# A change to a kernel

A Trainium2 kernel in raw Bass. Each change is traced through the code before it is run; then its result is given, and at the end why.

## The inputs

From the reference program:

~~~python
D_MODEL = 1024
BATCH = 1
SEQ = 2048
DEPTH = 1
DEC_BATCH = 8
DEC_SEQ = 4
PAST_LEN = 16384
PAGE_SIZE = 128
HG_WIDTH = D_MODEL // 2
HG_DK = 128
HG_DV = 128
HG_HEADS = HG_WIDTH // HG_DK
HG_CHUNK = 64
CM_WIDTH = D_MODEL - HG_WIDTH
CM_GROUPS = 4
CM_GROUP_DIM = CM_WIDTH // CM_GROUPS
CM_CHUNK = 128
IN_WIDTH = 4 * HG_WIDTH + 2 * CM_WIDTH
N_MEM = 256
X_HEADS = 4
X_HEAD_DIM = D_MODEL // X_HEADS
D_FF = 4 * D_MODEL
EPS = 1e-6
kernel_name = "hybrid_hgrn2_gmlp_memxattn_step"
_drawn_inputs = setup_inputs
def setup_inputs(seed: int = 0) -> dict:
    key = jax.random.key(seed)
    ks = jax.random.split(key, 32)
    def nrm(k, shape, scale):
        return jax.random.normal(k, shape, jnp.float32) * scale
    def gain(k, shape):
        return 1.0 + 0.02 * jax.random.normal(k, shape, jnp.float32)
    return {
        "x_prompt": nrm(ks[0], (BATCH, SEQ, D_MODEL), 1.0),
        "x_sample": nrm(ks[1], (DEC_BATCH, DEC_SEQ, D_MODEL), 1.0),
        "mem_prompt": nrm(ks[2], (BATCH, N_MEM, D_MODEL), 1.0),
        "state_hgrn": nrm(ks[3], (DEPTH, DEC_BATCH, HG_HEADS, HG_DK, HG_DV), 0.3),
        "cache_mem_k": nrm(ks[4], (DEPTH, DEC_BATCH, N_MEM, X_HEADS, X_HEAD_DIM), 1.0),
        "cache_mem_v": nrm(ks[5], (DEPTH, DEC_BATCH, N_MEM, X_HEADS, X_HEAD_DIM), 1.0),
        "lb_param": nrm(ks[6], (DEPTH + 1, HG_WIDTH), 0.5),
        "g_mix": gain(ks[7], (DEPTH, D_MODEL)),
        "w_in": nrm(ks[8], (DEPTH, D_MODEL, IN_WIDTH), D_MODEL ** -0.5),
        "hg_norm_g": gain(ks[9], (DEPTH, HG_WIDTH)),
        "ln_v_g": gain(ks[10], (DEPTH, CM_WIDTH)),
        "ln_v_b": nrm(ks[11], (DEPTH, CM_WIDTH), 0.02),
        "w_s": nrm(ks[12], (DEPTH, CM_GROUPS, CM_CHUNK, CM_CHUNK), CM_CHUNK ** -0.5),
        "b_s": gain(ks[13], (DEPTH, CM_GROUPS, CM_CHUNK)),
        "w_out": nrm(ks[14], (DEPTH, D_MODEL, D_MODEL), D_MODEL ** -0.5),
        "g_cross": gain(ks[15], (DEPTH, D_MODEL)),
        "g_mem": gain(ks[16], (DEPTH, D_MODEL)),
        "w_cq": nrm(ks[17], (DEPTH, D_MODEL, D_MODEL), D_MODEL ** -0.5),
        "w_ck": nrm(ks[18], (DEPTH, D_MODEL, D_MODEL), D_MODEL ** -0.5),
        "w_cv": nrm(ks[19], (DEPTH, D_MODEL, D_MODEL), D_MODEL ** -0.5),
        "w_co": nrm(ks[20], (DEPTH, D_MODEL, D_MODEL), D_MODEL ** -0.5),
        "g_mlp": gain(ks[21], (DEPTH, D_MODEL)),
        "w_up": nrm(ks[22], (DEPTH, D_MODEL, D_FF), D_MODEL ** -0.5),
        "w_down": nrm(ks[23], (DEPTH, D_FF, D_MODEL), D_FF ** -0.5),
        "g_final": gain(ks[24], (D_MODEL,)),
    }
def setup_inputs(seed=0):
    import zlib
    import numpy as np
    out = dict(_drawn_inputs(seed))
    spreads = {}
    factors = {'hg_norm_g': 8.0,
     'ln_v_g': 7.622,
     'ln_v_b': 7.611,
     'b_s': 6.128,
     'g_cross': 8.0,
     'g_mem': 2.848,
     'g_mlp': 3.258,
     'g_final': 8.174}
    for name, (base, spread) in spreads.items():
        noise = np.random.default_rng([zlib.crc32(name.encode()), seed]).standard_normal(out[name].shape)
        drawn = base * np.exp(spread * noise) if base else spread * noise
        out[name] = __import__('jax').numpy.asarray(drawn.astype(out[name].dtype))
    for name, factor in factors.items():
        out[name] = (out[name] * factor).astype(out[name].dtype)
    return out
~~~

## The kernel

This version passes the check below. Parts that the changes do not touch are left out, as marked.

~~~python
import concourse.bass as bass
from concourse import mybir
from contextlib import ExitStack
F32 = mybir.dt.float32
F32R = mybir.dt.float32r
ACT = mybir.ActivationFunctionType
ALU = mybir.AluOpType
AX = mybir.AxisListType
P = 128
D = 1024
KD = D // P
SEQ = 2048
# ... lines 13 to 15 left out
HG = 512
H = 4
# ... lines 18 to 21 left out
DB, DS = 8, 4
NS = DB * DS
EPS = 1e-6
# ... lines 25 to 27 left out
GROUP = 32
# ... lines 29 to 39 left out
SLV = 3
KV = 3
S_WEIGHTS = ([("zqf", "w_in", 0, 0), ("zig", "w_in", 0, D), ("zuv", "w_in", 0, 2 * D), ("wo", "w_out", 0, 0),
              ("cq", "w_cq", 0, 0), ("co", "w_co", 0, 0)]
             + [(f"up{j}", "w_up", 0, j * D) for j in range(4)] + [(f"dn{j}", "w_down", j * D, 0) for j in range(4)])
S_ORDER = [name for name, *_ in S_WEIGHTS]
# ... lines 46 to 65 left out
        self.sem, self.step, self.prime = sem, step, prime
# ... lines 67 to 76 left out
    def next(self):
        self.n += 1
        return self.n
# ... lines 80 to 92 left out
    for i, job in enumerate(mlp):
        if not last and job in (("dn", 6, 1), ("dn", 7, 1)):
# ... lines 95 to 120 left out
    def did(self, name):
        assert self.names[self.n] == name, (self.names[self.n], name)
        self.n += 1
        return self.sem
# ... lines 125 to 139 left out
def program(nc, I, O):
    jobs = Jobs()
    ctx = ExitStack()
    def sb(name, shape, dt=F32, stack=ctx):
        return stack.enter_context(nc.sbuf_tensor(name, shape, dt))
# ... lines 145 to 149 left out
    with ctx:
# ... lines 151 to 160 left out
        ident = sb("ident", [P, P])
# ... lines 162 to 164 left out
        hgg_row = sb("hgg_row", [P, HG])
# ... lines 166 to 170 left out
        gain = sb("gain", [P, D])
# ... lines 172 to 174 left out
        y0 = sb("y0", [P, 37])
        yt = sb("yt", [P, 37])
        rstd = sb("rstd", [P, 37])
# ... lines 178 to 184 stand in the diff
        a_lo = sb("a_lo", [P, KD, BT], F32R)
        with ExitStack() as z:
            sb("below_xs0", [P, 2 * D], F32, z)
            xs0 = sb("xs0", [NS, D], F32, z)
            xns0 = sb("xns0", [NS, D], F32, z)
        with ExitStack() as z:
            x = sb("x", [P, TT, D], F32, z)
        with ExitStack() as z:
# ... lines 193 to 198 left out
        with ExitStack() as z:
# ... lines 200 to 210 left out
            stats = sb("stats", [P, TT, 6], F32, z)
# ... lines 212 to 231 left out
        with ExitStack() as z:
# ... lines 233 to 237 left out
            wq = sb("wq", [P, 4, D], F32, z)
            sb("mem_nx", [P, 2, D], F32, z)
            wt_hi = [sb(f"wt_hi{i}", [P, KD, P], F32R, z) for i in range(2)]
            wt_lo = [sb(f"wt_lo{i}", [P, KD, P], F32R, z) for i in range(2)]
            mem_raw = [sb(f"mem_raw{i}", [P, 4, 512], F32, z) for i in range(2)]
            ws_raw = sb("ws_raw", [P, H, P], F32, z)
            lbp = sb("lbp", [P, 2, H], F32, z)
# ... lines 245 to 261 stand in the diff
            q_s = sb("q_s", [NS, D], F32, z)
            ca = sb("ca", [P, NM], F32, z)
            relu_s = [sb(f"relu_s{i}", [NS, 512], F32, z) for i in range(2)]
        with ExitStack() as z:
            sb("below_kts", [P, 10 * D], F32, z)
            kts = [sb(f"kts{i}", [P, KD, NM], F32, z) for i in range(2)]
        with ExitStack() as z:
# ... lines 269 to 275 stand in the diff
            below = sb("below_w_s", [P, 16936], F32, z)
            with ExitStack() as y:
                w_s = [sb(f"w_s{i}", [P, 4, D], F32, y) for i in range(2)]
# ... lines 279 to 289 stand in the diff
            with ExitStack() as y:
                sb("below_s_all", [P, 4 * D], F32, y)
                s_all = sb("s_all", [P, DB, NM], F32, y)
# ... lines 293 to 350 left out
        act_sem, dve_sem = sem("act_chain"), sem("dve_chain")
        s_consts_in, xs0_in, xs_in, gain_s_in, s0_in, vn_out, s_out_done = (
            sem(n) for n in ("s_consts_in", "xs0_in", "xs_in", "gain_s_in", "s0_in", "vn_out", "s_out_done"))
        w_s_in = [sem(f"w_s_in{i}") for i in range(2)]
        kv_in = [sem(f"kv_in{i}") for i in range(KV)]
        pe_s, act_s, dve_s = (Steps(sem(n), names) for n, names in (
            ("pe_steps", PE_STEPS), ("act_steps", ACT_STEPS), ("dve_steps", DVE_STEPS)))
        def step(name):
            steps, = (x for x in (pe_s, act_s, dve_s) if name in x.names)
            return steps.sem, steps.names.index(name) + 1
        def own_columns(m):
            return m[:, :, :, 0:DS]
        def of_request(m, k, b):
            return m[:, k].rearrange("p b s -> p (b s)")[:, b * NS:b * NS + NS]
# ... lines 365 to 367 left out
        SQ = slice(0, NS)
        def keys_part(ps, part):
            return ps[:, 2 * part:2 * part + 2, :].rearrange("p a (i m) -> p (a i) m", m=NM)
        def kv_loads(kind, r):
# ... lines 372 to 377 stand in the diff
        def done(pos, job):
            _, _, _, last, n = jobs.of[pos, job]
            if weight_tiles(job):
# ... lines 381 to 420 left out
        def feature_tiles(ps, width=P):
# ... lines 422 to 425 left out
        def _(sp):
# ... lines 427 to 477 left out
            def load_group(g):
                if g >= 3:
                    sp.wait_ge(mem_lo.sem, mem_lo.at(pos, g - 3 if g < 5 else g - 2))
                if g < 8:
                    r0, c0 = (g % 2) * 512, (g % 4 // 2) * 512
                    w = I["w_ck" if g < 4 else "w_cv"][0][r0:r0 + 512, c0:c0 + 512].rearrange("(k p) c -> p k c", p=P)
                    dst = raw_tiles(g)[:]
                else:
                    w = I["w_co"][0][(g - 8) * XD:(g - 7) * XD, :].rearrange("(k p) c -> p k c", p=P)
                    dst = raw_tiles(g)[:].rearrange("p (k a) c -> p k (a c)", k=2)
# ... lines 488 to 571 left out
            def load_product(name):
                _, w, row, col = S_WEIGHTS[S_ORDER.index(name)]
                for i in range(2):
                    sp.dma_start(w_s[i][:], I[w][0][row + 512 * i:row + 512 * i + 512, col:col + D].rearrange(
# ... lines 576 to 579 left out
                             ).then_inc(kv_in[b], 16)
            def load_gain_s(name):
                sp.dma_start(gain_s[:], I[name][0:1, :].broadcast_to([NS, D])).then_inc(gain_s_in, 16)
# ... lines 583 to 591 stand in the diff
                            sp.dma_start(w4[rows, g, :], I["w_s"][0, g, 0:DS, 0:DS].rearrange("t s -> s t")
                                         ).then_inc(s_consts_in, 16)
                        sp.dma_start(b4[rows, :], I["b_s"][0, :, 0:DS].rearrange("g t -> t g")
                                     ).then_inc(s_consts_in, 16)
                load_product("zqf")
            def sample_loads(pos, e):
                if pos == "first":
                    if e in (1, 2):
                        sp.wait_ge(*step(("zqf", "zig")[e - 1]))
                        load_product(("zig", "zuv")[e - 1])
                    if e == 3:
                        sp.wait_ge(*step("zuv"))
                        sp.dma_start(s0[:], I["state_hgrn"][0].rearrange("b h k v -> k b h v")).then_inc(s0_in, 16)
# ... lines 605 to 681 left out
        def _(pe):
# ... lines 683 to 736 left out
            def to_columns(name, ps, tiles):
                for i, t in enumerate(tiles):
                    m = nc.tensor.transpose(ps[:, i * NS:i * NS + NS], t, ident[0:NS, 0:NS])
                m.then_inc(pe_s.did(name), 1)
            def tiles_of(t, n=KD):
                return [t[:, k * P:k * P + P] for k in range(n)]
# ... lines 743 to 801 left out
            def within_chunk(pos, u):
# ... lines 803 to 807 left out
                for j in range(2):
                    keys, queries = kq[:, 0, c, 2 * p + j], kq[:, 1, c, 2 * p + j]
                    for l in range(LEVELS):
# ... lines 811 to 813 left out
                        for g in range(P // GROUP):
                            own = slice(g * GROUP, g * GROUP + GROUP)
                            if l < GROUP_LEVELS:
                                to = ps[own, 3, (2 * l + j) * GROUP:(2 * l + j + 1) * GROUP]
                                q = queries[:, own]
                                if l:
                                    to, q = (t.rearrange("p (n w) -> p n w", w=w)[:, :, w // 2:] for t in (to, q))
                            else:
# ... lines 822 to 824 left out
                                to, q = ps[own, 2, j * P + right.start:j * P + right.stop], queries[:, right]
# ... lines 826 to 935 left out
            def sample_products(pos, e, point):
# ... lines 937 to 944 left out
                def product(name, src=xt):
                    for i in range(2):
                        pe.wait_ge(w_s_in[i], 16 * (S_ORDER.index(name) + 1))
                    for k in range(KD):
                        for c in range(2):
                            rows = slice((2 * (k % 2) + c) * NS, (2 * (k % 2) + c + 1) * NS)
                            m = nc.tensor.matmul(ps[rows, 0, :], src[:, k, :], w_s[k // 4][:, k % 4, c * 512:c * 512 + 512],
                                                 start=(k < 2), stop=(k >= KD - 2))
                    m.then_inc(pe_s.did(name), 1)
                def keys_transposed(r):
                    b, n = kv_loads("k", r)
                    pe.wait_ge(kv_in[b], 16 * n)
                    for k in range(KD):
                        for t in range(MT):
                            m = nc.tensor.transpose(ps[:, k // 2, (k % 2) * NM + t * P:(k % 2) * NM + t * P + P],
# ... lines 960 to 970 stand in the diff
                        b, n = kv_loads("v", r)
                        pe.wait_ge(kv_in[b], 16 * n)
# ... lines 973 to 980 left out
                if (pos, e, point) == ("first", 1, "b"):
                    pe.wait_ge(*step("zfq"))
                    to_columns("zt", ps[:, 1, :], tiles_of(zfq[:, 0, :], H) + tiles_of(zfq[:, 1, :], H))
                if (pos, e, point) == ("first", 2, "a"):
                    product("zig")
                if (pos, e, point) == ("first", 2, "b"):
                    pe.wait_ge(*step("scaled"))
# ... lines 988 to 1010 stand in the diff
                        m = nc.tensor.matmul(ps[SQ, 1, g * P:g * P + P], ws_s[:, g].rearrange("p b t -> p (b t)"),
                                             vn_s[:, g * P:g * P + P], start=True, stop=True)
                    m.then_inc(pe_s.did("mix"), 1)
                if (pos, e, point) == ("first", 5, "a"):
                    pe.wait_ge(*step("kd_rows"))
                    pe.wait_ge(*step("vm"))
                    states(0)
                if (pos, e, point) == ("first", 5, "b"):
                    pe.wait_ge(*step("new0"))
# ... lines 1020 to 1026 stand in the diff
                if (pos, e, point) == ("second", 1, "b"):
                    pe.wait_ge(*step("xn2"))
                    to_columns("n2", ps[:, 1, :], tiles_of(xns))
# ... lines 1030 to 1035 left out
                if pos == "second" and 3 <= e <= 6:
# ... lines 1037 to 1043 left out
                    if point == "c":
# ... lines 1045 to 1047 left out
                        for i in range(2):
                            for k in (0, 2, 4, 6, 1, 3, 5, 7):
                                rows = slice(k // 2 * NS, k // 2 * NS + NS)
# ... lines 1051 to 1076 left out
                if (pos, e) in ups:
# ... lines 1078 to 1081 left out
                    if point == "b":
                        pe.wait_ge(*step(f"sq{j}"))
# ... lines 1084 to 1090 left out
        def _(act):
            link = Links(act_sem)
            tables = nc.scalar.preload_act_table_set
            def rsqrt(pos, tag, n):
                tables("natural_log_exp_and_others")
                act.wait_ge(var_ready.sem, var_ready.at(pos, tag))
                c = slice(stat(tag), stat(tag) + n)
                nc.scalar.activation(lnv[:, c], var[:, c], ACT.Ln).then_inc(act_sem, 1)
                act.wait_ge(act_sem, link.next())
                nc.scalar.activation(y0[:, c], lnv[:, c], ACT.Exp, scale=-0.5).then_inc(rstd0_ready.sem, 1)
            def squares(tag, tiles, junk):
# ... lines 1102 to 1113 stand in the diff
                nc.scalar.activation(dst, src, ACT.Copy, scale=scale).then_inc(hi_ready.sem, 1)
            def n1_squares(pos, p):
                t = 2 * p
# ... lines 1117 to 1125 left out
            def split_hi(g):
# ... lines 1127 to 1129 left out
                nc.scalar.copy(ring_half(g)[:, :, 0, :], raw_tiles(g)[:]).then_inc(mem_hi.sem, 1)
            def rows_out(name, c):
# ... lines 1132 to 1134 left out
                nc.scalar.copy(kn[c][:], out_of(pos, (name, c))[:, 0:MT, :]).then_inc(evacuated_of(pos, (name, c)), 1)
# ... lines 1136 to 1184 left out
            def sample_scalar(pos, e):
                ps = half[other_half(pos, e)]
                if (pos, e) == ("first", 1):
# ... lines 1188 to 1192 left out
                    nc.scalar.activation(qq_s[:], zt[:, 1], ACT.Sigmoid).then_inc(act_s.did("sig"), 1)
                if (pos, e) == ("first", 2):
                    tables("natural_log_exp_and_others")
                    act.wait_ge(*step("sig"))
                    for h in range(H):
                        ins = nc.scalar.activation(bb_s[:, h, :], bb_s[:, h, :], ACT.Ln, scale=oml[:, h:h + 1],
                                                   bias=lb[:, h:h + 1])
                    ins.then_inc(act_s.did("logf"), 1)
                    act.wait_ge(*step("args"))
                    nc.scalar.activation(dec_s[:], dec_s[:], ACT.Abs).then_inc(act_sem, 1)
                    act.wait_ge(act_sem, link.next())
                    nc.scalar.activation(dec_s[:], dec_s[:], ACT.Exp, scale=-1.0).then_inc(act_s.did("decays"), 1)
                    tables("sigmoid_and_others")
# ... lines 1206 to 1212 stand in the diff
                    nc.scalar.activation(vn_s[:], vn_s[:], ACT.Gelu_apprx_tanh).then_inc(act_s.did("zv_gelu"), 1)
                    nc.scalar.activation(u_s[:], u_s[:], ACT.Gelu_apprx_tanh).then_inc(act_s.did("zu_gelu"), 1)
                    rsqrt_s("ln", 1, var_s, lnv_s, y0_s)
                    act.wait_ge(*step("vn"))
# ... lines 1217 to 1224 stand in the diff
                    act.wait_ge(vn_out, 16)
                if (pos, e) == ("second", 1):
                    rsqrt_s("n2", 1, var_s, lnv_s, y0_s)
                if pos == "second" and 3 <= e <= 6:
                    for i in range(2):
                        r = 2 * (e - 3) + i
                        act.wait_ge(*step(f"kt{r}"))
                        nc.scalar.copy(kts[i][:, 0:4, :], keys_part(ps, 0)).then_inc(act_s.did(f"kts{r}_0"), 1)
                    act.wait_ge(*step(f"sc{e - 3}"))
                    nc.scalar.copy(s_all[:, 2 * (e - 3):2 * (e - 3) + 2, :], ps[:, 0, :].rearrange("p (i m) -> p i m", m=NM)
                                   ).then_inc(act_s.did(f"s_rows{e - 3}"), 1)
                if (pos, e) == ("second", 7):
# ... lines 1237 to 1241 left out
                    ins.then_inc(act_s.did("p_exp"), 1)
                    act.wait_ge(*step("pt"))
                    nc.scalar.copy(p_t[:, 0:8, :], ps[:, 0:2, :].rearrange("p a (i c) -> p (a i) c", c=P)
                                   ).then_inc(act_s.did("pt_0"), 1)
                if (pos, e) == ("third", 1):
                    act.wait_ge(*step("pv0"))
                    nc.scalar.copy(ca[:], ps[:, 0, 0:XD]).then_inc(act_s.did("ca0"), 1)
# ... lines 1249 to 1254 left out
            def block_scalar(pos, b, last):
# ... lines 1256 to 1266 left out
                def unit_out(u):
# ... lines 1268 to 1278 left out
                    for j in range(2):
                        i = 2 * p + j
                        ins = nc.scalar.activation(osq[:, j, :], vv[:, c, i * P:i * P + P], ACT.Square,
                                                   accum_out=ss[:, 4 * c + i:4 * c + i + 1])
# ... lines 1283 to 1333 left out
                def exps(g, t):
                    act.wait_ge(max_ready.sem, max_ready.at(pos, g * TT + t))
                    ps = out_of(pos, ("sc", g))
                    for j in range(2):
                        h = 2 * g + j
                        ins = nc.scalar.activation(pp[:, t, h * NM:h * NM + NM], ps[:, t, j * NM:j * NM + NM], ACT.Exp,
                                                   scale=rstd[:, stat("n2") + t:stat("n2") + t + 1],
# ... lines 1341 to 1373 left out
        def _(dve):
# ... lines 1375 to 1419 left out
                    scaled_row("n1" + "ab"[p], i, xn[:, t + i, :], nx[i][:])
            def n1_lo(pos, p):
                dst, src = pair(pos, p, a_lo)
# ... lines 1423 to 1440 stand in the diff
                nc.vector.tensor_tensor_reduce(out=dst, in0=src, in1=src, scale=1.0, scalar=0.0, op0=ALU.mult, op1=ALU.add,
                                               accum_out=stats[0][SQ, 0:1]).then_inc(dve_sem, 1)
                dve.wait_ge(dve_sem, link.next())
                newton_s(tag, 1, 1.0 / D, stats)
                nc.vector.scalar_tensor_tensor(dst, src, stats[4][SQ, 0:1], g, ALU.mult, ALU.mult
                                               ).then_inc(dve_s.did(name), 1)
            def columns(job, name, ps, n=KD, dst=xt):
                dve.wait_ge(*step(job))
                nc.vector.tensor_copy(dst[:, 0:n, :], ps[:, 0:n * NS].rearrange(
                    "p (k s) -> p k s", s=NS)).then_inc(dve_s.did(name), 1)
            stats_s = (ss_s, var_s, y0_s, yt_s, rstd_s)
            def split_lo(g):
                dve.wait_ge(mem_hi.sem, mem_hi.at(pos, g))
                nc.vector.tensor_tensor(ring_half(g)[:, :, 1, :], raw_tiles(g)[:], ring_half(g)[:, :, 0, :].bitcast(F32),
                                        ALU.subtract).then_inc(mem_lo.sem, 1)
# ... lines 1456 to 1471 left out
            for g in range(1, P // GROUP):
                rows = slice(g * GROUP, g * GROUP + GROUP)
# ... lines 1474 to 1511 left out
            nc.vector.tensor_tensor(ws_t[:], half[1][:, 3, :].rearrange("p (g c) -> p g c", c=P),
                                    masks[:, 7:8, :].to_broadcast([P, H, P]), ALU.mult).then_inc(setup_ready, 1)
# ... lines 1514 to 1525 left out
            def quadrant(ps, c, p):
                return ps[(2 * p + c) * NS:(2 * p + c + 1) * NS, 0, :]
            def product_rows(job, ps, dst):
                dve.wait_ge(*step(job))
                for c in range(2):
                    ins = nc.vector.tensor_copy(dst[c], quadrant(ps, c, 0))
                ins.then_inc(dve_sem, 1)
                dve.wait_ge(dve_sem, link.next())
# ... lines 1534 to 1539 stand in the diff
                    for c in range(2):
                        col = slice(c * 512, c * 512 + 512)
                        ins = nc.vector.tensor_tensor(xs[:, col], quadrant(ps, c, p), xs[:, col], ALU.add)
# ... lines 1543 to 1545 left out
                ins.then_inc(dve_s.did(name), 1)
                dve.wait_ge(*step(name))
            def sample_vector(pos, e):
                ps = half[other_half(pos, e)]
                if (pos, e) == ("first", 1):
                    product_rows("zqf", ps, (zfq[:, 1, :], zfq[:, 0, :])).then_inc(dve_s.did("zfq"), 1)
# ... lines 1552 to 1554 left out
                    nc.vector.tensor_tensor(qq_s[:], qq_s[:], ps[:, 1, H * NS:2 * H * NS].rearrange(
                        "p (h s) -> p h s", s=NS), ALU.mult).then_inc(dve_s.did("qq"), 1)
                if (pos, e) == ("first", 2):
                    dve.wait_ge(*step("logf"))
                    lf = requests(bb_s[:])
                    for t in range(1, DS):
                        nc.vector.tensor_tensor(lf[:, :, t], lf[:, :, t], lf[:, :, t - 1], ALU.add).then_inc(dve_sem, 1)
                        dve.wait_ge(dve_sem, link.next())
                    for l in range(1, SLV):
                        w = 1 << l
                        src, dst = (t.rearrange("p h (n w) -> p (h n) w", w=w) for t in (bb_s[:], dec_s[:, l - 1]))
# ... lines 1566 to 1568 left out
                    nc.vector.tensor_tensor(requests(dec_s[:, SLV]), lf[:, :, DS - 1:DS].to_broadcast(
                        [P, H * DB, DS]), lf, ALU.subtract).then_inc(dve_s.did("args"), 1)
                    dve.wait_ge(*step("decays"))
                    for l in range(1, SLV):
                        w = 1 << l
                        v, k, q = (t.rearrange("p h (n w) -> p (h n) w", w=w) for t in (dec_s[:, l - 1], kk_s[:], qq_s[:]))
                        nc.vector.tensor_tensor(v[:, :, 0:w // 2], v[:, :, 0:w // 2], k[:, :, 0:w // 2], ALU.mult)
                        nc.vector.tensor_tensor(v[:, :, w // 2:w], v[:, :, w // 2:w], q[:, :, w // 2:w], ALU.mult)
                    for h in range(H):
# ... lines 1578 to 1591 stand in the diff
                    product_rows("zuv", ps, (u_s[:], vn_s[:])).then_inc(dve_s.did("zuv_rows"), 1)
                    nc.vector.memset(qe_m[:], 0.0).then_inc(dve_sem, 1)
# ... lines 1594 to 1600 stand in the diff
                    dve.wait_ge(dve_sem, link.next())
                    nc.vector.tensor_copy(yt_s[:, 0:1], st_s[SQ, 0:1])
                    nc.vector.bn_aggr(st_s[SQ, 6:8], st_s[SQ, 0:6]).then_inc(dve_sem, 1)
                    dve.wait_ge(dve_sem, link.next())
                    nc.vector.tensor_scalar(var_s[:, 0:1], st_s[SQ, 7:8], EPS, None, ALU.add).then_inc(dve_s.did("var_ln"), 1)
                    newton_s("ln", 1, None, stats_s)
                    nc.vector.tensor_scalar(vn_s[:], vn_s[:], st_s[SQ, 6:7], rstd_s[:, 0:1], ALU.subtract, ALU.mult
                                            ).then_inc(dve_sem, 1)
                    dve.wait_ge(dve_sem, link.next())
                    nc.vector.tensor_tensor(vn_s[:], vn_s[:], lng_row[SQ, :], ALU.mult).then_inc(dve_sem, 1)
                    dve.wait_ge(dve_sem, link.next())
                    nc.vector.tensor_tensor(vn_s[:], vn_s[:], lnb_row[SQ, :], ALU.add).then_inc(dve_s.did("vn"), 1)
                    for h in range(H):
                        ins = nc.vector.tensor_tensor(qe_m[:, h, :, 0:DS],
                                                      dec_s[:, SLV - 1, h].rearrange("p (b t) -> p b t", t=DS),
                                                      qq_s[:, h].rearrange("p (b t) -> p b t", t=DS), ALU.mult)
# ... lines 1617 to 1628 stand in the diff
                        col = slice(g * P, g * P + P)
# ... lines 1630 to 1655 stand in the diff
                if (pos, e) == ("second", 1):
                    dve.wait_ge(xs_in, 16)
                    product_added("wo", "x_wo", ps)
                    dve.wait_ge(gain_s_in, 16)
                    norm_s("n2", "xn2", xs[:], xns[:], gain_s[:], stats_s)
                    columns("n2", "xt2", ps[:, 1, :])
                if (pos, e) == ("second", 2):
                    product_rows("cq", ps, (q_s[:, 0:512], q_s[:, 512:D])).then_inc(dve_s.did("q_rows"), 1)
                    columns("qt", "qt_cols", ps[:, 1, :])
                if pos == "second" and 3 <= e <= 6:
                    for i in range(2):
                        r = 2 * (e - 3) + i
                        dve.wait_ge(*step(f"kt{r}"))
                        nc.vector.tensor_copy(kts[i][:, 4:8, :], keys_part(ps, 1)).then_inc(dve_s.did(f"kts{r}_1"), 1)
                if (pos, e) == ("second", 7):
                    dve.wait_ge(*step(f"s_rows{DB // 2 - 1}"))
                    nc.vector.tensor_reduce(mx_s[:], s_all[:], AX.X, ALU.max, negate=True).then_inc(dve_sem, 1)
                    dve.wait_ge(dve_sem, link.next())
                    nc.vector.tensor_scalar(mx_s[:], mx_s[:], ATT_SCALE, None, ALU.mult).then_inc(dve_s.did("max"), 1)
# ... lines 1675 to 1677 left out
                    nc.vector.tensor_tensor(rinv_s[:], rinv_s[:], own[:], ALU.mult).then_inc(dve_sem, 1)
                    dve.wait_ge(dve_sem, link.next())
                    nc.vector.tensor_tensor(s_all[:], s_all[:], rinv_s[:, :, None].to_broadcast([P, DB, NM]), ALU.mult
                                            ).then_inc(dve_s.did("p_rows"), 1)
                    dve.wait_ge(*step("pt"))
                    nc.vector.tensor_copy(p_t[:, 8:16, :], ps[:, 2:4, :].rearrange("p a (i c) -> p (a i) c", c=P)
                                          ).then_inc(dve_s.did("pt_1"), 1)
# ... lines 1685 to 1712 left out
            def block_vector(pos, last):
# ... lines 1714 to 1759 left out
                def mixed(t):
# ... lines 1761 to 1961 left out
    arrays, I = {}, {}
# ... lines 1963 to 1965 left out
        I[name] = nc.dram_tensor(f"in_{name}", a.shape, _mybir.dt.from_np(a.dtype), kind="ExternalInput").ap()
# ... lines 1967 to 1970 left out
~~~

## The check

Each version is built for the chip and then run in the instruction-level simulator with its race detector on. The run must end, and the outputs must be finite and agree with the reference within bounds. A version can fail by a data race, a semaphore race, a deadlock, NaN or inf, wrong values, a read of memory that it has not written, or a refusal by the build. The simulator fills memory that was never written with NaN and refuses most reads of bytes that still belong to an earlier tile.

## Change 1, to the kernel above

~~~diff
--- before.py
+++ after.py
@@ -178,7 +178,7 @@
         state = sb("state", [P, H, P])
         own = sb("own", [P, DB])
         tri_own = sb("tri_own", [NS, DB, DS])
-        masks_s = sb("masks_s", [NS, SLV, NS])
+        masks_s = sb("masks_s", [P, SLV, NS])
         w4 = sb("w4", [NS, H, DS])
         b4 = sb("b4", [NS, H])
         a_hi = sb("a_hi", [P, KD, BT], F32R)
@@ -245,17 +245,15 @@
             lbm = sb("lbm", [P, H], F32, z)
         with ExitStack() as z:
             sb("below_rows_s", [P, 10 * D], F32, z)
-            v_s, gate_s, u_s, vn_s = (sb(n, [NS, HG], F32, z) for n in ("v_s", "gate_s", "u_s", "vn_s"))
+            u_s, vn_s = (sb(n, [NS, HG], F32, z) for n in ("u_s", "vn_s"))
+            v_s, gate_s, kd_s, o_s = (sb(n, [P, P], F32, z) for n in ("v_s", "gate_s", "kd_s", "o_s"))
             zfq = sb("zfq", [NS, 2, HG], F32, z)
             kk_s, qq_s, bb_s = (sb(n, [P, H, NS], F32, z) for n in ("kk_s", "qq_s", "bb_s"))
             dec_s = sb("dec_s", [P, SLV + 1, H, NS], F32, z)
-            att_s = sb("att_s", [NS, H, NS], F32, z)
+            att_s = sb("att_s", [P, NS], F32, z)
         with ExitStack() as z:
             sb("below_tmp_s", [P, 11 * D], F32, z)
-            tmp_s = sb("tmp_s", [NS, H, SLV, NS], F32, z)
-        with ExitStack() as z:
-            sb("below_kd_s", [P, 12 * D], F32, z)
-            kd_s, o_s = (sb(n, [NS, HG], F32, z) for n in ("kd_s", "o_s"))
+            tmp_s = sb("tmp_s", [P, SLV, NS], F32, z)
         with ExitStack() as z:
             sb("below_xns", [P, 10 * D], F32, z)
             xns = sb("xns", [NS, D], F32, z)
@@ -269,7 +267,7 @@
             sb("below_small_s", [P, 16696], F32, z)
             ws_s = sb("ws_s", [NS, H, DB, DS], F32, z)
             el_s = sb("el_s", [P, H, DB], F32, z)
-            ss_s, var_s, lnv_s, y0_s, yt_s, rstd_s = (sb(n, [NS, H], F32, z) for n in (
+            ss_s, var_s, lnv_s, y0_s, yt_s, rstd_s = (sb(n, [P, H], F32, z) for n in (
                 "ss_s", "var_s", "lnv_s", "y0_s", "yt_s", "rstd_s"))
             st_s, mx_s, sum_s, rinv_s = (sb(n, [P, DB], F32, z) for n in ("st_s", "mx_s", "sum_s", "rinv_s"))
         with ExitStack() as z:
@@ -279,11 +277,11 @@
                 xt = sb("xt", [P, KD, NS], F32, y)
             with ExitStack() as y:
                 s0 = sb("s0", [P, DB, H, P], F32, y)
-                vm = sb("vm", [NS, DB, HG], F32, y)
+                vm = sb("vm", [P, DB, P], F32, y)
             with ExitStack() as y:
                 sb("below_qe_m", [P, 4 * D], F32, y)
                 qe_m = sb("qe_m", [P, H, DB, SG], F32, y)
-                osq_s = sb("osq_s", [NS, HG], F32, y)
+                osq_s = sb("osq_s", [P, P], F32, y)
             with ExitStack() as y:
                 kv = [sb(f"kv{i}", [P, MT, D], F32, y) for i in range(KV)]
                 p_t = sb("p_t", [P, DB * MT, P], F32, y)
@@ -372,6 +370,8 @@
             order = [r % 2 for r in range(DB)] + [i for g in V_GROUPS for i in range(len(g))]
             n = r + (DB if kind == "v" else 0)
             return order[n], sum(i == order[n] for i in order[:n + 1])
+        def head_rows(h):
+            return slice(h * NS, h * NS + NS)
         def other_half(pos, e):
             h, *_ = jobs.of[pos, ("up", e)]
             return 1 - h
@@ -583,9 +583,9 @@
             def first_sample_loads():
                 with nc.allow_non_contiguous_dma(reason="small constants"):
                     for h in range(H):
-                        sp.dma_start(own[h * NS:h * NS + NS, :], I["c_own"]).then_inc(s_consts_in, 16)
+                        sp.dma_start(own[head_rows(h), :], I["c_own"]).then_inc(s_consts_in, 16)
+                        sp.dma_start(masks_s[head_rows(h)], I["c_masks_s"]).then_inc(s_consts_in, 16)
                     sp.dma_start(tri_own[:], I["c_tri_own"]).then_inc(s_consts_in, 16)
-                    sp.dma_start(masks_s[:], I["c_masks_s"]).then_inc(s_consts_in, 16)
                     for r in range(DB):
                         rows = slice(r * DS, r * DS + DS)
                         for g in range(H):
@@ -960,11 +960,9 @@
                                                     kv[b][:, t, k * P:k * P + P], ident[:])
                     m.then_inc(pe_s.did(f"kt{r}"), 1)
                 def states(i):
-                    for j in range(4 * i, 4 * i + 4):
-                        h, r0 = divmod(j, 2)
-                        col = slice(h * P, h * P + P)
-                        m = nc.tensor.matmul(ps[:, j % 4, :], kd_s[:, col], vm[:, 4 * r0:4 * r0 + 4, col], start=True,
-                                             stop=True)
+                    for h in range(H):
+                        rows = head_rows(h)
+                        m = nc.tensor.matmul(ps[:, h, :], kd_s[rows, :], vm[rows, 4 * i:4 * i + 4, :], start=True, stop=True)
                     m.then_inc(pe_s.did(f"st{i}"), 1)
                 def attended(i):
                     for j, r in enumerate(V_GROUPS[i]):
@@ -988,23 +986,23 @@
                     for h in range(H):
                         for l in range(SLV):
                             lhs, rhs = (kk_s[:, h, :], qq_s[:, h, :]) if l == 0 else [dec_s[:, l - 1, h, :]] * 2
-                            c = (h * SLV + l) * NS
-                            m = nc.tensor.matmul(ps[SQ, 1, c:c + NS], lhs, rhs, start=True, stop=True)
+                            m = nc.tensor.matmul(ps[head_rows(h), 1, l * NS:l * NS + NS], lhs, rhs, start=True, stop=True)
                     m.then_inc(pe_s.did("lv"), 1)
                     for h in range(H):
-                        m = nc.tensor.transpose(ps[SQ, 2, h * P:h * P + P], dec_s[:, SLV, h, :], ident[:])
+                        m = nc.tensor.matmul(ps[head_rows(h), 2, 0:P], dec_s[:, SLV, h, :], ident[:], start=True, stop=True)
                     m.then_inc(pe_s.did("kt"), 1)
                 if (pos, e, point) == ("first", 3, "a"):
                     product("zuv")
                 if (pos, e, point) == ("first", 4, "a"):
                     pe.wait_ge(s0_in, 16)
                     pe.wait_ge(*step("qe"))
+                    for r in range(DB):
+                        for h in range(H):
+                            nc.tensor.matmul(ps[head_rows(h), 0, 0:P], of_request(qe_m, h, r), s0[:, r, h, :],
+                                             start=(r == 0), stop=False)
                     for h in range(H):
-                        o = ps[SQ, 0, h * P:h * P + P]
-                        nc.tensor.matmul(o, att_s[:, h, :], v_s[:, h * P:h * P + P], start=True, stop=False)
-                        for r in range(DB):
-                            m = nc.tensor.matmul(o, of_request(qe_m, h, r), s0[:, r, h, :], start=False,
-                                                 stop=(r == DB - 1))
+                        rows = head_rows(h)
+                        m = nc.tensor.matmul(ps[rows, 0, 0:P], att_s[rows, :], v_s[rows, :], start=False, stop=True)
                     m.then_inc(pe_s.did("o"), 1)
                 if (pos, e, point) == ("first", 4, "b"):
                     for g in range(H):
@@ -1020,7 +1018,8 @@
                     states(1)
                 if (pos, e, point) == ("first", 6, "a"):
                     pe.wait_ge(*step("mixed"))
-                    to_columns("ot", ps[:, 0, :], tiles_of(o_s, H) + tiles_of(u_s, H))
+                    nc.tensor.transpose(ps[:, 0, 0:P], o_s[:], ident[:])
+                    to_columns("ot", ps[:, 0, P:2 * P], tiles_of(u_s, H))
                 if (pos, e, point) == ("second", 1, "a"):
                     pe.wait_ge(*step("xt_ot"))
                     product("wo")
@@ -1102,12 +1101,12 @@
                 for i, t in enumerate(tiles):
                     ins = nc.scalar.activation(junk[i], t, ACT.Square, accum_out=ss[:, stat(tag) + i:stat(tag) + i + 1])
                 ins.then_inc(ssq_ready.sem, 1)
-            def rsqrt_s(tag, n, v, l, y):
+            def rsqrt_s(tag, n, v, l, y, rows=SQ):
                 tables("natural_log_exp_and_others")
                 act.wait_ge(*step("var_" + tag))
-                nc.scalar.activation(l[SQ, 0:n], v[SQ, 0:n], ACT.Ln).then_inc(act_sem, 1)
+                nc.scalar.activation(l[rows, 0:n], v[rows, 0:n], ACT.Ln).then_inc(act_sem, 1)
                 act.wait_ge(act_sem, link.next())
-                nc.scalar.activation(y[SQ, 0:n], l[SQ, 0:n], ACT.Exp, scale=-0.5
+                nc.scalar.activation(y[rows, 0:n], l[rows, 0:n], ACT.Exp, scale=-0.5
                                      ).then_inc(act_s.did("rstd_" + tag), 1)
             def round_hi(pos, job, dst, src, scale=1.0):
                 act.wait_ge(*done(pos, job))
@@ -1206,7 +1205,7 @@
                     act.wait_ge(*step("zig_rows"))
                     nc.scalar.activation(gate_s[:], gate_s[:], ACT.Sigmoid).then_inc(act_s.did("gate"), 1)
                     act.wait_ge(*step("kt"))
-                    nc.scalar.copy(kd_s[:], ps[SQ, 2, :]).then_inc(act_s.did("kd_rows"), 1)
+                    nc.scalar.copy(kd_s[:], ps[:, 2, 0:P]).then_inc(act_s.did("kd_rows"), 1)
                 if (pos, e) == ("first", 3):
                     tables("gelu_apprx_tanh_and_others")
                     act.wait_ge(*step("zuv_rows"))
@@ -1217,8 +1216,8 @@
                     act.dma_start(O[6][0].rearrange("b t c -> (b t) c"), vn_s[:]).then_inc(vn_out, 16)
                 if (pos, e) == ("first", 4):
                     act.wait_ge(*step("o"))
-                    nc.scalar.copy(o_s[:], ps[SQ, 0, :]).then_inc(act_s.did("o_rows"), 1)
-                    rsqrt_s("o", H, var_s, lnv_s, y0_s)
+                    nc.scalar.copy(o_s[:], ps[:, 0, 0:P]).then_inc(act_s.did("o_rows"), 1)
+                    rsqrt_s("o", 1, var_s, lnv_s, y0_s, slice(0, P))
                 if (pos, e) == ("first", 5):
                     act.wait_ge(*step("new1"))
                     act.dma_start(O[3][0].rearrange("b h k v -> k b h v"), s0[:]).then_inc(s_out_done, 16)
@@ -1423,18 +1422,18 @@
                 rest_lo(pos, ("n1", p), dst, pair(pos, p, a_hi)[0], src)
             pos = "mem"
             dve.wait_ge(mem_in, 48)
-            def newton_s(tag, n, inv, stats):
+            def newton_s(tag, n, inv, stats, rows=SQ):
                 sq, v, y, t, r = stats
                 if inv:
-                    nc.vector.tensor_scalar(v[SQ, 0:n], sq[SQ, 0:n], inv, EPS, ALU.mult, ALU.add
+                    nc.vector.tensor_scalar(v[rows, 0:n], sq[rows, 0:n], inv, EPS, ALU.mult, ALU.add
                                             ).then_inc(dve_s.did("var_" + tag), 1)
                 dve.wait_ge(*step("rstd_" + tag))
-                nc.vector.scalar_tensor_tensor(t[SQ, 0:n], y[SQ, 0:n], -0.5, y[SQ, 0:n], ALU.mult, ALU.mult
+                nc.vector.scalar_tensor_tensor(t[rows, 0:n], y[rows, 0:n], -0.5, y[rows, 0:n], ALU.mult, ALU.mult
                                                ).then_inc(dve_sem, 1)
                 dve.wait_ge(dve_sem, link.next())
-                nc.vector.tensor_tensor(t[SQ, 0:n], t[SQ, 0:n], v[SQ, 0:n], ALU.mult).then_inc(dve_sem, 1)
+                nc.vector.tensor_tensor(t[rows, 0:n], t[rows, 0:n], v[rows, 0:n], ALU.mult).then_inc(dve_sem, 1)
                 dve.wait_ge(dve_sem, link.next())
-                nc.vector.scalar_tensor_tensor(r[SQ, 0:n], t[SQ, 0:n], 1.5, y[SQ, 0:n], ALU.add, ALU.mult
+                nc.vector.scalar_tensor_tensor(r[rows, 0:n], t[rows, 0:n], 1.5, y[rows, 0:n], ALU.add, ALU.mult
                                                ).then_inc(dve_sem, 1)
                 dve.wait_ge(dve_sem, link.next())
             def norm_s(tag, name, src, dst, g, stats):
@@ -1534,6 +1533,20 @@
                 for c in range(2):
                     ins = nc.vector.tensor_tensor(dst[c], quadrant(ps, c, 1), dst[c], ALU.add)
                 return ins
+            def product_head_rows(job, ps, dst):
+                dve.wait_ge(*step(job))
+                for p in range(2):
+                    for c in range(2):
+                        for h in range(H):
+                            to, part = dst[c][head_rows(h), :], quadrant(ps, c, p)[:, h * P:h * P + P]
+                            if p == 0:
+                                ins = nc.vector.tensor_copy(to, part)
+                            else:
+                                ins = nc.vector.tensor_tensor(to, part, to, ALU.add)
+                    if p == 0:
+                        ins.then_inc(dve_sem, 1)
+                        dve.wait_ge(dve_sem, link.next())
+                return ins
             def product_added(job, name, ps):
                 dve.wait_ge(*step(job))
                 for p in range(2):
@@ -1578,14 +1591,13 @@
                         nc.vector.tensor_copy(el_s[:, h, :],
                                               dec_s[:, SLV - 1, h].rearrange("p (b t) -> p b t", t=DS)[:, :, DS - 1])
                     nc.vector.tensor_tensor(dec_s[:, SLV], dec_s[:, SLV], kk_s[:], ALU.mult).then_inc(dve_s.did("scaled"), 1)
-                    product_rows("zig", ps, (v_s[:], gate_s[:])).then_inc(dve_s.did("zig_rows"), 1)
-                    dve.wait_ge(s_consts_in, 16 * (H + 2 + 5 * DB))
+                    product_head_rows("zig", ps, (v_s, gate_s)).then_inc(dve_s.did("zig_rows"), 1)
+                    dve.wait_ge(s_consts_in, 16 * (2 * H + 1 + 5 * DB))
                     dve.wait_ge(*step("lv"))
-                    nc.vector.tensor_tensor(tmp_s[:], ps[SQ, 1, 0:H * SLV * NS].rearrange("p (h l s) -> p h l s", l=SLV, s=NS),
-                                            masks_s[:, None, :, :].to_broadcast([NS, H, SLV, NS]), ALU.mult
-                                            ).then_inc(dve_sem, 1)
+                    nc.vector.tensor_tensor(tmp_s[:], ps[:, 1, 0:SLV * NS].rearrange("p (l s) -> p l s", s=NS),
+                                            masks_s[:], ALU.mult).then_inc(dve_sem, 1)
                     dve.wait_ge(dve_sem, link.next())
-                    nc.vector.tensor_reduce(att_s[:], tmp_s[:].rearrange("p h l s -> p h s l"), AX.X, ALU.add
+                    nc.vector.tensor_reduce(att_s[:], tmp_s[:].rearrange("p l s -> p s l"), AX.X, ALU.add
                                             ).then_inc(dve_s.did("att"), 1)
                 if (pos, e) == ("first", 3):
                     dve.wait_ge(*step("att"))
@@ -1594,7 +1606,9 @@
                     nc.vector.tensor_tensor(ws_s[:], w4[:, :, None, :].to_broadcast([NS, H, DB, DS]),
                                             tri_own[:, None, :, :].to_broadcast([NS, H, DB, DS]), ALU.mult)
                     dve.wait_ge(*step("gate"))
-                    nc.vector.tensor_tensor(gate_s[:], gate_s[:], hgg_row[SQ, :], ALU.mult)
+                    for h in range(H):
+                        rows = head_rows(h)
+                        nc.vector.tensor_tensor(gate_s[rows, :], gate_s[rows, :], hgg_row[rows, h * P:h * P + P], ALU.mult)
                     dve.wait_ge(*step("zv_gelu"))
                     nc.vector.bn_stats(st_s[SQ, 0:6], vn_s[:]).then_inc(dve_sem, 1)
                     link.next()
@@ -1617,12 +1631,10 @@
                     ins.then_inc(dve_s.did("qe"), 1)
                 if (pos, e) == ("first", 4):
                     dve.wait_ge(*step("o_rows"))
-                    nc.vector.tensor_tensor(osq_s[:], o_s[:], o_s[:], ALU.mult).then_inc(dve_sem, 1)
+                    nc.vector.tensor_tensor_reduce(out=osq_s[:], in0=o_s[:], in1=o_s[:], scale=1.0, scalar=0.0, op0=ALU.mult,
+                                                   op1=ALU.add, accum_out=ss_s[:, 0:1]).then_inc(dve_sem, 1)
                     dve.wait_ge(dve_sem, link.next())
-                    nc.vector.tensor_reduce(ss_s[:], osq_s[:].rearrange("p (h c) -> p h c", h=H), AX.X, ALU.add
-                                            ).then_inc(dve_sem, 1)
-                    dve.wait_ge(dve_sem, link.next())
-                    newton_s("o", H, 1.0 / P, stats_s)
+                    newton_s("o", 1, 1.0 / P, stats_s, slice(0, P))
                     dve.wait_ge(*step("mix"))
                     dve.wait_ge(*step("zu_gelu"))
                     for g in range(H):
@@ -1630,26 +1642,22 @@
                         ins = nc.vector.scalar_tensor_tensor(u_s[:, col], ps[SQ, 1, col], b4[:, g:g + 1], u_s[:, col],
                                                              ALU.add, ALU.mult)
                     ins.then_inc(dve_s.did("mixed_cm"), 1)
-                    for h in range(H):
-                        col = slice(h * P, h * P + P)
-                        ins = nc.vector.scalar_tensor_tensor(o_s[:, col], o_s[:, col], rstd_s[:, h:h + 1], gate_s[:, col],
-                                                             ALU.mult, ALU.mult)
-                    ins.then_inc(dve_s.did("mixed"), 1)
+                    nc.vector.scalar_tensor_tensor(o_s[:], o_s[:], rstd_s[:, 0:1], gate_s[:], ALU.mult, ALU.mult
+                                                   ).then_inc(dve_s.did("mixed"), 1)
                     for h in range(H):
                         ins = nc.vector.tensor_tensor(s0[:, :, h, :], s0[:, :, h, :],
                                                       el_s[:, h, :, None].to_broadcast([P, DB, P]), ALU.mult)
                     ins.then_inc(dve_sem, 1)
                 if (pos, e) == ("first", 5):
-                    nc.vector.tensor_tensor(vm[:], v_s[:, None, :].to_broadcast([NS, DB, HG]),
-                                            own[SQ, :, None].to_broadcast([NS, DB, HG]), ALU.mult
+                    nc.vector.tensor_tensor(vm[:], v_s[:, None, :].to_broadcast([P, DB, P]),
+                                            own[:, :, None].to_broadcast([P, DB, P]), ALU.mult
                                             ).then_inc(dve_s.did("vm"), 1)
                     dve.wait_ge(dve_sem, link.next())
                     for i in range(2):
                         dve.wait_ge(*step(f"st{i}"))
-                        for j in range(4 * i, 4 * i + 4):
-                            h, r0 = divmod(j, 2)
-                            t = s0[:, 4 * r0:4 * r0 + 4, h, :]
-                            ins = nc.vector.tensor_tensor(t, ps[:, j % 4, :].rearrange("p (b v) -> p b v", v=P), t, ALU.add)
+                        for h in range(H):
+                            t = s0[:, 4 * i:4 * i + 4, h, :]
+                            ins = nc.vector.tensor_tensor(t, ps[:, h, :].rearrange("p (b v) -> p b v", v=P), t, ALU.add)
                         ins.then_inc(dve_s.did(f"new{i}"), 1)
                 if (pos, e) == ("first", 6):
                     columns("ot", "xt_ot", ps[:, 0, :])
~~~

### Trace

1. The diff in order.
 - `masks_s` goes from NS to P partitions.
 - The row area changes: `u_s, vn_s` now come first, then `v_s, gate_s, kd_s, o_s` as [P,P]. `att_s` becomes [P,NS], `tmp_s` becomes [P,SLV,NS], and the `below_kd_s` block goes.
 - `ss_s`..`rstd_s` become P partitions, `vm` [P,DB,P], `osq_s` [P,P].
 - `head_rows(h)` is added.
 - The loads of `own` and `masks_s` go per head on `s_consts_in`.
 - PE: `states` uses 4 matmuls with K=32. `lv` goes to bank 1 and `kt` to bank 2, one quadrant per head. `o` goes to bank 0, and `ot` is one full transpose plus four small ones.
 - ACT: `rsqrt_s` takes rows, and the `kd_s` and `o_s` copies cover 128 partitions.
 - DVE: `newton_s` takes rows. `product_head_rows`, the masks, the gate gain, the square reduce, `mixed`, `vm` and the state adds are rewritten.

2. Semaphore count for the constants. The four head trips give 2 DMAs each, 8 in all. `tri_own` adds 1. Each of the 8 requests gives 4 of `w4` and 1 of `b4`, 40 in all. The total is 49 DMAs. The wait is `16 * (2 * H + 1 + 5 * DB)` = 16*49. The full count means all landed, so this closes.

3. `product_head_rows`. At p=0, c=0, h=0 it copies `quadrant(ps,0,0)[:,0:128]`, partitions 0-31, to `v_s[0:32]`. At p=0, c=1, h=3 it copies partitions 32-63, columns 384-511, to `gate_s[96:128]`. One increment and `dve.wait_ge(dve_sem, link.next())` follow. At p=1 it adds partitions 64-95 and 96-127. Each add has one PSUM input and one SBUF input, so neither the one-PSUM-input limit nor the two-SBUF-quadrant hang applies. The last add carries `zig_rows`. The values are right at that point.

4. `lv` and `kt`. Head 0 writes `ps[0:32, 1, 0:32]` and head 3, l=2 writes `ps[96:128, 1, 64:96]`. Every matmul is a single group with disjoint columns, so cleared bits cost no data. `kt` multiplies `dec_s[:, SLV, h, :]` by identity, giving [32,128] in quadrant h of bank 2. ACT then copies `ps[:, 2, 0:P]`, with all four quadrants written before `kt` is incremented. This closes.

5. Could `o` lose its partial sums through `start`? For r=0 each head has `start=True` in its own quadrant of bank 0. The Trainium skill's page on PSUM says the zero region is the bank times the written quadrants, so h=1 leaves h=0's bits set. Trips r=1..7 accumulate, and the last matmul adds `att_s[rows]`, `v_s[rows]` with `start=False`. The row tile and quadrant both equal h for these last four, so no two different small row tiles meet in one bank × quadrant. The grouping is sound; its operands remain to be checked.

6. Who owns the bytes of the moved tensors? The sibling `ExitStack` blocks open at the same base, so the filler sizes give offsets, here in floats per partition.
 - `below_rows_s` is 10*1024 = 10240. New: `u_s` 10240-10751, `vn_s` 10752-11263, `v_s` 11264-11391, `gate_s` 11392-11519, `kd_s` 11520-11647, `o_s` 11648-11775, `zfq` 11776-12799, then `kk_s`, `qq_s`, `bb_s` to 13951, less 768 checked below.
 - `below_tmp_s` is 11*1024 = 11264. `tmp_s` has SLV*NS = 3*32 = 96 floats: 11264-11359.

7. Correction to the tail of step 6: the three 128-float tensors after `zfq` run 12800-13183, `dec_s` (4*4*32 = 512) 13184-13695, `att_s` 13696-13727. All lie above `tmp_s`. The head of the list stands: `tmp_s` covers the first 96 of the 128 columns of `v_s`. In the old layout 11264 was `u_s`, which is first written in e=3 after `tmp_s` is finished with, so the alias was harmless there.

8. Are `v_s` and `tmp_s` live together? In (`first`, 2) DVE runs `product_head_rows("zig", ps, (v_s, gate_s))`, then waits for the constants and `lv`. It then runs `nc.vector.tensor_tensor(tmp_s[:], ps[:, 1, 0:SLV * NS]..., masks_s[:], ALU.mult)`. This overwrites `v_s[:, 0:96]` on all 128 partitions. The reduce reads `tmp_s` and writes `att_s` correctly. No later line rewrites `v_s`. In (`first`, 4) PE reads `v_s[rows, :]` for `o`, and in (`first`, 5) DVE reads `v_s[:, None, :]` into `vm` for the new state. Both take masked score products in columns 0-95 where the value projection should stand.

9. Is this met first as a race? Both writers are on DVE, whose queue the Trainium skill's PSUM page calls strict FIFO. The reader on PE waits for `qe`, incremented after both. `gate_s` starts at 11392, past 11359, so ACT's sigmoid over it does not touch `tmp_s`. Nothing unordered appears between engines.

10. NaN or unwritten memory? `tmp_s` is PSUM data times masks, all written and finite. The bytes hold live values, so no NaN fill is read. Both names belong to tensors laid out up front.

11. Remaining places. `xns` at 10240-11263 now lies over `u_s, vn_s`; its first write is in `second`, after `ot` and the `vn_out` wait. `states` sends each head to its own bank h with N = 4*128 = 512, one full bank, and the adds use the same `4 * i:4 * i + 4`. The `ot` transpose gives column h*32+s, which is what `columns` expects as k, s. `rstd_s[:, 0:1]` is per head row and matches 1/P. `hgg_row[rows, h*P...]` and `gate_s[rows]` start in one quadrant. These close.

12. Forecast. The overlap is certain on every schedule: three quarters of the columns of `v_s` are replaced, spoiling the sample rows' attention output and the returned state `O[3]`. The replacement is finite. Values should differ from the reference well past any bound; an ownership refusal by the simulator is the lesser alternative.

Verdict before the run: it gives wrong values (chance of passing: 3 in 100).

### Result

The version was refused by the build.

~~~text
AssertionError: tensor_copy partition size mismatch: AP[0] has 128 partitions, AP[1] has 32 partitions
  line 1372, in program: @block.vector
  line 1946, in _: block_vector(b, b == "last")
  line 1926, in block_vector: sample_vector(pos, e + 1)
  line 1616, in sample_vector: nc.vector.tensor_copy(yt_s[:, 0:1], st_s[SQ, 0:1])
~~~

## Trying a fix

The message gives AP[0], `yt_s[:, 0:1]`, 128 partitions and AP[1], `st_s[SQ, 0:1]`, 32. The change widened `ss_s` through `rstd_s` from NS to P, but the layer norm in (`first`, 3) still takes their full partition range. The same slip stands in `var_s[:, 0:1]` beside `st_s[SQ, 7:8]` and in `rstd_s[:, 0:1]` as a scalar of the 32-row `vn_s`. All three need `SQ`; the head norm keeps 128 rows. Behind the refusal stands the overlap of step 8: `tmp_s` at 11264 overwrites 96 columns of `v_s`. A filler of `10 * D` puts it at 10240 to 10335, inside `u_s`, which is written only after the wait for `att`. Moving `v_s` instead would shift more tensors.

~~~diff
--- before.py
+++ after.py
@@ -253,5 +253,5 @@
             att_s = sb("att_s", [P, NS], F32, z)
         with ExitStack() as z:
-            sb("below_tmp_s", [P, 11 * D], F32, z)
+            sb("below_tmp_s", [P, 10 * D], F32, z)
             tmp_s = sb("tmp_s", [P, SLV, NS], F32, z)
         with ExitStack() as z:
@@ -1614,10 +1614,10 @@
                     link.next()
                     dve.wait_ge(dve_sem, link.next())
-                    nc.vector.tensor_copy(yt_s[:, 0:1], st_s[SQ, 0:1])
+                    nc.vector.tensor_copy(yt_s[SQ, 0:1], st_s[SQ, 0:1])
                     nc.vector.bn_aggr(st_s[SQ, 6:8], st_s[SQ, 0:6]).then_inc(dve_sem, 1)
                     dve.wait_ge(dve_sem, link.next())
-                    nc.vector.tensor_scalar(var_s[:, 0:1], st_s[SQ, 7:8], EPS, None, ALU.add).then_inc(dve_s.did("var_ln"), 1)
+                    nc.vector.tensor_scalar(var_s[SQ, 0:1], st_s[SQ, 7:8], EPS, None, ALU.add).then_inc(dve_s.did("var_ln"), 1)
                     newton_s("ln", 1, None, stats_s)
-                    nc.vector.tensor_scalar(vn_s[:], vn_s[:], st_s[SQ, 6:7], rstd_s[:, 0:1], ALU.subtract, ALU.mult
+                    nc.vector.tensor_scalar(vn_s[:], vn_s[:], st_s[SQ, 6:7], rstd_s[SQ, 0:1], ALU.subtract, ALU.mult
                                             ).then_inc(dve_sem, 1)
                     dve.wait_ge(dve_sem, link.next())
~~~

All three layer norm operands then cover 32 rows, and `v_s` keeps its columns until `o` and `vm` have read them. No semaphore count changes, and the filler only shrinks. The new alias of `tmp_s` with `u_s` is ordered by `att` on the Vector engine. What remains is a full-partition use of the widened tensors in left-out lines, or a complaint about the full and 32-row tiles that share a quadrant in `o`. Passing is likely. Chance of passing: 77 in 100.

The patched version passed the check.

The pass confirms that the build accepts the `SQ` slices and that the patched program agrees with the reference; it was not run on a chip. The patch cures the refusal for the check and keeps every part of the change. It adds no wait. No run tested one hunk alone, so neither the need for the `var_s` and `rstd_s` slices nor the harm of the `v_s` overlap is proven by itself.

## Why change 1 failed

The rule that decides is equal partition counts for the two operands of `tensor_copy`, and it comes from the message. Before the change `yt_s` had NS rows, so a bare `:` and `SQ` both meant the same rows; the same held for `var_s` and `rstd_s`.

For the second fault the rule is that sibling blocks share a base, so the filler fixes where `tmp_s` starts and the layout of the row block decides whose bytes lie there. The change moved `v_s` to that place and left the filler as it was. Before the change those bytes belonged to `u_s`, which was not yet live.

On a chip. The build refuses this version, so no program exists and nothing reaches a chip.

The trace in hindsight. Step 1 recorded that `ss_s`..`rstd_s` become P partitions, yet no step visited their unchanged users in (`first`, 3). Step 11 checked `rstd_s[:, 0:1]` only in the head-wise use. The context line `nc.vector.tensor_copy(yt_s[:, 0:1], st_s[SQ, 0:1])` was printed; comparing its two operands shows the refusal. Step 12 forecast wrong values, which need a program that is built and run; the refusal comes before that.

The arithmetic of steps 6 to 8 recounts correctly, and the patched version does not have that overlap. The outcome of the overlap alone is not run.

Step 9 is weak: it closed the order of the `v_s` adds and the `tmp_s` write by FIFO issue alone, though no wait on `zig_rows` stands between them. Whether the race detector would report that pair is not run.

To carry over. When a tensor's partition count changes, find every unchanged line that slices it with a bare `:` and compare partition counts with the other operands before weighing values or aliasing.
